# A change to a kernel

A Trainium2 kernel in raw Bass. Each change is traced through the code before it is run; then its result is given, and at the end why.

## The inputs

From the reference program:

~~~python
D_MODEL = 1024
BATCH = 1
SEQ = 512
DEPTH = 1
SB_HEADS = 8
SB_HEAD_DIM = 128
SB_WIDTH = SB_HEADS * SB_HEAD_DIM
SB_BLOCK = 128
GDN_HEADS = 8
GDN_HEAD_DIM = 128
GDN_WIDTH = GDN_HEADS * GDN_HEAD_DIM
GDN_CONV = 4
GDN_CHUNK = 64
PEER_HEADS = 8
PEER_N_KEYS = 128
PEER_N_EXPERTS = PEER_N_KEYS * PEER_N_KEYS
PEER_D_KEY = 256
PEER_HALF = PEER_D_KEY // 2
PEER_TOPK = 16
PEER_TOKEN_BLOCK = 128
IN_WIDTH = 3 * SB_WIDTH + 3 * GDN_WIDTH + GDN_WIDTH + 2 * GDN_HEADS + 2 * D_MODEL
EPS = 1e-6
N_MIXERS = 2
N_A_LAYERS = (DEPTH + N_MIXERS - 1) // N_MIXERS
N_B_LAYERS = DEPTH // N_MIXERS
A_HEADS = D_MODEL // 128
A_HEAD_DIM = 128
A_V_DIM = 128
Q_RANK = 256
KV_RANK = 256
IDX_HEADS = 8
IDX_DIM = 64
TOPK_MAX = 256
Q_BLOCK = 128
A_IN = Q_RANK + KV_RANK + IDX_DIM + IDX_HEADS
NUM_BUCKETS = 32
MAX_DISTANCE = 128
G_HEADS = 4
G_KD = D_MODEL // 2
G_VD = D_MODEL
G_DK = G_KD // G_HEADS
G_DV = G_VD // G_HEADS
G_RANK = 16
GATE_TAU = 16.0
CHUNK = 64
D_FF = 2816
CONV_WIDTH = 3
def setup_inputs(seed=0):
    out = dict(first_inputs(seed))
    for name, value in second_inputs(seed + 1).items():
        if name != "x":
            out[name + "_2"] = value
    return out
def setup_inputs(seed=0):
    import zlib
    import numpy as np
    out = dict(_drawn_inputs(seed))
    spreads = {}
    factors = {'sb_q_norm_w': 5.517,
     'sb_k_norm_w': 5.589,
     'gdn_out_norm_w': 3.811,
     'ffn_norm_w': 2.732,
     'rel_bias_2': 3.404,
     'a_g_cq_2': 3.614,
     'a_g_ckv_2': 3.582,
     'g_mix_2': 2.726,
     'f_conv_b_2': 7.211,
     'g_ffn_2': 3.005}
    for name, (base, spread) in spreads.items():
        noise = np.random.default_rng([zlib.crc32(name.encode()), seed]).standard_normal(out[name].shape)
        drawn = base * np.exp(spread * noise) if base else spread * noise
        out[name] = __import__('jax').numpy.asarray(drawn.astype(out[name].dtype))
    for name, factor in factors.items():
        out[name] = (out[name] * factor).astype(out[name].dtype)
    return out
~~~

## The kernel

This version passes the check below. Parts that the changes do not touch are left out, as marked.

~~~python
import numpy as np
import concourse.bass as bass
from concourse import mybir
from contextlib import ExitStack
F32 = mybir.dt.float32
F32R = mybir.dt.float32r
U32 = mybir.dt.uint32
ALU = mybir.AluOpType
ACT = mybir.ActivationFunctionType
AX = mybir.AxisListType
P = 128
S = 512
NT = S // P
D = 1024
KT = D // P
CH = 2048
# ... lines 17 to 29 left out
    def __init__(self, sem, by=1):
        self.sem, self.by, self.n, self.at, self.total = sem, by, 0, {}, 0
        Steps.every.append(self)
    def up(self, *key):
        self.n += self.by
        self.at[key] = self.n
        return self.sem, self.by
    def of(self, *key):
        return self.sem, self.at.get(key, 1) if Steps.counting else self.at[key]
    def end(self):
        return self.sem, self.total
class Ring:
    every = []
    def __init__(self, banks):
        self.banks, self.gone = banks, {}
        self.again()
        Ring.every.append(self)
    def again(self):
        self.n, self.holds, self.before, self.place = 0, {}, {}, {}
    def take(self, *key):
        i = self.n % len(self.banks)
        self.n += 1
        self.before[key], self.holds[i], self.place[key] = self.holds.get(i), key, self.banks[i]
        return self.banks[i]
    def bank(self, *key):
        return self.place[key]
    def out(self, steps, *key):
        got = steps.up(*key)
        self.gone[key] = (steps.sem, steps.n)
        return got
    def empty(self, *key):
        was = self.gone.get(self.before[key])
        return [was] if was else []
class Dry:
    def wait_ge(self, sem, value):
        pass
    def then_inc(self, sem, by):
        return self
# ... lines 68 to 72 left out
class Weights:
    def __init__(self, new, name, places, width=CH):
        self.places, self.items, self.parts, self.free = places, [], [], {}
# ... lines 76 to 80 left out
    def plan(self, *items):
        for kind, src, n in items:
            if kind == "parts":
                self.parts.append(len(self.items))
            self.items.append((kind, src, n))
        return self
    def tile(self, k):
        return self.raw[:, k % self.places, 0:self.items[k][2]]
    def dest(self, k):
        src, dst = self.items[k][1], self.tile(k)
        return dst.rearrange("p (a b) -> p a b", a=src.shape[1]) if len(src.shape) == 3 else dst
    def low(self, k):
        return self.lo_pool if k >= self.pool_from else self.lo_done
    def landed(self, k):
        return self.land[k % self.places].of(k)
    def pair(self, k):
        return [self.hl[self.parts.index(k) % 2][:, q, 0:self.items[k][2]] for q in range(2)]
    def used(self, k, steps, *key):
        self.free[k] = (steps, key)
# ... lines 100 to 105 left out
class New:
# ... lines 107 to 113 left out
    def sb(self, s, shape, dt=F32, scope=None):
        return (scope or self.scope).enter_context(self.nc.sbuf_tensor(self.name(s), shape, dt))
    def steps(self, stage):
        return [Steps(self.sem(f"{stage}_{q}_done")) for q in ("pe", "act", "dve", "pool")]
    def lands(self, s):
        return Steps(self.sem(s), 16)
def r32(ap):
    return ap.bitcast(F32)
def build(nc, a):
    ctx = ExitStack()
    new = New(nc, ctx)
    bank = ctx.enter_context(nc.psum_tensor("bank", [P, 8, 512], F32))
    banks = [bank[:, i, :] for i in range(8)]
# ... lines 127 to 131 left out
    x1 = new.sb("x1", [P, NT, D])
# ... lines 133 to 139 left out
    VO = a["vec_at"]
    vcol = lambda n, i=0, w=1: vec[:, VO[n] + i:VO[n] + i + w]
    blk = lambda t: slice(t * P, (t + 1) * P)
# ... lines 143 to 145 left out
    def fetch(e, W, k):
        if k >= len(W.items):
            return
        if k >= W.places:
            old = k - W.places
            e.wait_ge(*(W.low(old).of(old) if W.items[old][0] == "parts" else W.use_done(old)))
        e.dma_start(W.dest(k), W.items[k][1]).then_inc(*W.land[k % W.places].up(k))
    def split_hi(e, W, k):
        if k < len(W.items) and W.items[k][0] == "parts":
            e.wait_ge(*W.landed(k))
            if W.before(k) is not None:
                e.wait_ge(*W.use_done(W.before(k)))
            e.activation(W.pair(k)[0], W.tile(k), ACT.Copy).then_inc(*W.hi_done.up(k))
    def split_lo(e, W, k):
        if k < len(W.items) and W.items[k][0] == "parts":
            hi, lo = W.pair(k)
            e.wait_ge(*W.hi_done.of(k))
            e.tensor_tensor(lo, W.tile(k), r32(hi), ALU.subtract).then_inc(*W.low(k).up(k))
    def three(e, out, l, r, start, stop):
        e.matmul(out, l[0], r[0], start=start, stop=False)
        e.matmul(out, l[0], r[1], start=False, stop=False)
        return e.matmul(out, l[1], r[0], start=False, stop=stop)
    def proj_T(e, out, W, k, f):
        hi, lo = (x.rearrange("p (k f) -> p k f", k=KT) for x in W.pair(k))
        for kt in range(KT):
            i = three(e, out, (hi[:, kt, blk(f)], lo[:, kt, blk(f)]), (HH[:, kt, :], HL[:, kt, :]),
                      kt == 0, kt == KT - 1)
        return i
    def proj_rows(e, out, W, k, tb):
        hi, lo = (x.rearrange("p (k f) -> p k f", k=KT) for x in W.pair(k))
        for kt in range(KT):
# ... lines 177 to 179 left out
    def whole_T(e, out, w, f, src):
        for k in range(8):
            i = e.matmul(out, w[:, k, blk(f)], src(k), start=k == 0, stop=k == 7)
        return i
    def square_x(e, A, xs, tb):
        e.activation(xs[tb], x1[:, tb, :], ACT.Square, accum_out=small[:, tb:tb + 1]).then_inc(*A.up("ss", tb))
    def var_x(e, A, V, t0, n):
        e.wait_ge(*A.of("ss", t0 + n - 1))
        e.tensor_scalar(small[:, 4 + t0:4 + t0 + n], small[:, t0:t0 + n], 1.0 / D, EPS, ALU.mult,
                        ALU.add).then_inc(*V.up("var", t0))
    def root_x(e, A, V, t0, n):
        e.wait_ge(*V.of("var", t0))
        e.activation(small[:, 4 + t0:4 + t0 + n], small[:, 4 + t0:4 + t0 + n], ACT.Sqrt).then_inc(*A.up("root", t0))
    def scale_x(e, A, V, xs, t0, n):
        e.wait_ge(*A.of("root", t0))
        e.reciprocal(small[:, 4 + t0:4 + t0 + n], small[:, 4 + t0:4 + t0 + n]).then_inc(*V.up("rstd", t0))
        e.wait_ge(*V.of("rstd", t0))
        for tb in range(t0, t0 + n):
            e.tensor_scalar(xs[tb], x1[:, tb, :], small[:, 4 + tb:5 + tb], None,
                            ALU.mult).then_inc(*V.up("xs", tb))
    def turn_x(e, T, V, R, xs):
        for kt in range(KT):
            b = R.take("x", kt)
            for s in R.empty("x", kt):
                e.wait_ge(*s)
            for tb in range(NT):
                if kt == 0:
                    e.wait_ge(*V.of("xs", tb))
                i = e.transpose(b[:, blk(tb)], xs[tb][:, blk(kt)], ident)
            i.then_inc(*T.up("x", kt))
    def high_x(e, T, A, R, scale_of):
        for kt in range(KT):
            e.wait_ge(*T.of("x", kt))
            e.activation(HH[:, kt, :], R.bank("x", kt)[:, :], ACT.Copy,
                         scale=scale_of(kt)).then_inc(*A.up("hi", kt))
    def low_x(e, A, V, R, scale_of):
        for kt in range(KT):
            e.wait_ge(*A.of("hi", kt))
            e.scalar_tensor_tensor(out=HL[:, kt, :], in0=R.bank("x", kt)[:, :], scalar=scale_of(kt),
                                   in1=r32(HH[:, kt, :]), op0=ALU.mult,
                                   op1=ALU.subtract).then_inc(*R.out(V, "x", kt))
    def shifted_x(e, T, A, V, R, tmps, scale_of, bias_of):
        for kt in range(KT):
            e.wait_ge(*T.of("x", kt))
            if kt >= 2:
                e.wait_ge(*V.of("lo", kt - 2))
            e.activation(tmps[kt % 2], R.bank("x", kt)[:, :], ACT.Identity, scale=scale_of(kt),
                         bias=bias_of(kt)).then_inc(*R.out(A, "x", kt))
    def split_x(e, A, V, tmps):
        for kt in range(KT):
            e.wait_ge(*A.of("x", kt))
            e.tensor_copy(HH[:, kt, :], tmps[kt % 2]).then_inc(*V.up("hi", kt))
            e.wait_ge(*V.of("hi", kt))
            e.tensor_tensor(HL[:, kt, :], tmps[kt % 2], r32(HH[:, kt, :]),
                            ALU.subtract).then_inc(*V.up("lo", kt))
    def all_done(e, *stage):
        for steps in stage:
            if steps.total:
                e.wait_ge(*steps.end())
    mix = ExitStack()
    new.scope = mix
    W = Weights(new, "w", 3)
    W.hl = [new.sb(f"whl{i}", [P, 2, CH], F32R) for i in range(2)]
    for p in range(4):
# ... lines 244 to 253 stand in the diff
    R1 = Ring(banks)
    with ExitStack() as ph:
        xn = new.sb("xn", [P, NT, D], scope=ph)
        xs1 = [xn[:, tb, :] for tb in range(NT)]
    def sp_norm1(e):
        for tb in range(NT):
            e.dma_start(x1[:, tb, :], a["x"][0, blk(tb), :]).then_inc(*x_land[tb].up("x"))
        e.dma_start(cst[:, :, :], a["consts"]).then_inc(*c_land.up("c"))
        e.dma_start(vec[:, 0:a["vecs"].shape[1]], a["vecs"]).then_inc(*v_land.up("v"))
        for k in range(3):
            fetch(e, W, k)
    def act_norm1(e):
        T, A, V, G = N1
        for tb in range(NT):
            e.wait_ge(*x_land[tb].of("x"))
            square_x(e, A, xs1, tb)
        root_x(e, A, V, 0, NT)
        e.wait_ge(*v_land.of("v"))
        high_x(e, T, A, R1, lambda kt: vcol("mix_norm_w", kt))
    def dve_norm1(e):
        T, A, V, G = N1
# ... lines 275 to 280 left out
        T, A, V, G = N1
# ... lines 282 to 286 left out
    cin = [new.sb(f"cin{i}", [P, S + 3]) for i in range(2)]
    qkv = [[new.sb(f"gq{i}", [P, S]) for i in range(8)]]
    GP = new.steps("gdn_proj")
    def pe_gdn_proj(e, R, g, seg):
        T, A, V, G = GP
        if seg < 8:
            k = 12 + 4 * g + seg // 2
            if seg % 2 == 0:
                e.wait_ge(*W.low(k).of(k))
# ... lines 296 to 298 left out
            proj_T(e, b[:, :], W, k, seg % 2).then_inc(*T.up("gp", g, seg))
            if seg % 2:
                W.used(k, T, "gp", g, seg)
        if seg in (11, 13):
            for f in range(2):
# ... lines 304 to 308 left out
                e.matmul(b[:, :], ones, cin[f][:, 3:], start=True, stop=True).then_inc(*T.up("gn", g, i))
    def act_gdn_proj(e, R, g, seg):
        T, A, V, G = GP
        Q = qkv[g % 2]
        if seg < 8:
# ... lines 314 to 316 left out
            if seg >= 6:
                if g >= 2:
                    e.wait_ge(*GH[2].of("og", 2 * (g - 2) + seg % 2))
                e.activation(Q[seg][:, :], R.bank("gp", g, seg)[:, :], ACT.Copy).then_inc(*R.out(A, "gp", g, seg))
            else:
# ... lines 322 to 327 left out
                e.activation(cin[seg % 2][:, 3:], R.bank("gp", g, seg)[:, :],
                             ACT.Copy).then_inc(*R.out(A, "gp", g, seg))
# ... lines 330 to 333 left out
        if seg in (10, 12):
            for f in range(2):
# ... lines 336 to 338 left out
                e.activation(cin[f][:, 3:], Q[i][:, :], ACT.Square).then_inc(*A.up("sq", g, i))
        if seg in (11, 13):
            e.preload_act_table_set(LN_SET)
            for f in range(2):
# ... lines 343 to 347 left out
                e.activation(cin[f][:, 3:], cin[f][:, 3:], ACT.Exp, scale=-0.5).then_inc(*A.up("rs", g, i))
    def dve_gdn_proj(e, R, g, seg):
        T, A, V, G = GP
# ... lines 351 to 353 left out
        if seg < 6:
            c, at = cin[seg % 2], ((seg // 2) * 8 + g * 2 + seg % 2) * 4
            if g >= 2:
                e.wait_ge(*GH[2].of("og", 2 * (g - 2) + seg % 2))
# ... lines 358 to 361 left out
            e.scalar_tensor_tensor(out=Q[seg][:, :], in0=c[:, 1:S + 1], scalar=vcol("conv", at + 1),
                                   in1=Q[seg][:, :], op0=ALU.mult, op1=ALU.add).then_inc(*V.up("cv1", g, seg))
# ... lines 364 to 379 left out
    SB = new.steps("sb")
# ... lines 381 to 386 left out
        new.scope = ph
# ... lines 388 to 400 left out
    new.scope = mix
    def pe_sb_norm(e, pair, wi):
        T, A, V, G = SB
# ... lines 404 to 409 left out
        T, A, V, G = SB
# ... lines 411 to 417 left out
        T, A, V, G = SB
# ... lines 419 to 424 left out
    def pe_sb_proj(e, pair, seg):
        T, A, V, G = SB
# ... lines 427 to 438 left out
        elif seg < 6:
# ... lines 440 to 445 left out
            for i in range(2):
                last = proj_rows(e, b[:, i * 256:(i + 1) * 256], W, k, 2 * half + i)
# ... lines 448 to 453 left out
        T, A, V, G = SB
# ... lines 455 to 489 left out
        T, A, V, G = SB
# ... lines 491 to 523 left out
        T, A, V, G = SB
# ... lines 525 to 544 left out
        T, A, V, G = SB
# ... lines 546 to 561 left out
        T, A, V, G = SB
# ... lines 563 to 575 left out
        T, A, V, G = SB
# ... lines 577 to 580 left out
        T, A, V, G = SB
# ... lines 582 to 605 left out
        T, A, V, G = SB
# ... lines 607 to 627 left out
        T, A, V, G = SB
# ... lines 629 to 661 left out
        for pair in range(4):
# ... lines 663 to 676 left out
        for pair in range(4):
# ... lines 678 to 688 left out
        T, A, V, G = GP
# ... lines 690 to 693 left out
        for pair in range(4):
# ... lines 695 to 705 left out
        for pair in range(4):
# ... lines 707 to 716 left out
        for pair in range(4):
# ... lines 718 to 724 left out
    GH = new.steps("gdn")
# ... lines 726 to 729 left out
    o_gd = new.sb("o_gd", [P, 8, S])
    with ExitStack() as ph:
        new.scope = ph
# ... lines 733 to 736 left out
    new.scope = mix
# ... lines 738 to 740 left out
        T, A, V, G = GH
# ... lines 742 to 860 left out
        T, A, V, G = GH
# ... lines 862 to 892 left out
    def dve_gdn_head(e, h, seg):
        T, A, V, G = GH
# ... lines 895 to 922 left out
        if 3 <= seg < 3 + 2 * LV:
# ... lines 924 to 930 left out
            else:
                if l < LV - 1:
                    e.wait_ge(*T.of("x", h, l))
                    e.tensor_tensor(B["X"][:, :, :], B["X"][:, :, :], in4(R3.bank("x", h, l)),
                                    ALU.subtract).then_inc(*R3.out(V, "x", h, l))
                e.wait_ge(*T.of("xt", h, l))
                e.tensor_tensor(B["XT"][:, :, :], B["XT"][:, :, :], in4(R3.bank("xt", h, l)),
                                ALU.subtract).then_inc(*R3.out(V, "xt", h, l))
        if 16 <= seg < 24:
            tb, second = divmod(seg - 16, 2)
            s, vn = St[f], B["L"][:, tb, :]
            if tb and not second:
                e.wait_ge(*T.of("sv", h, tb))
                e.tensor_tensor(vn, vn, R3.bank("sv", h, tb)[:, 0:P], ALU.subtract).then_inc(*R3.out(V, "sv", h, tb))
            if second and tb < NT - 1:
# ... lines 946 to 949 left out
                else:
                    e.scalar_tensor_tensor(out=s[:, :], in0=s[:, :], scalar=B["EG"][:, tb, P - 1:P], in1=b[:, 0:P],
                                           op0=ALU.mult, op1=ALU.add).then_inc(*R3.out(V, "ss", h, tb))
        if seg == 24:
# ... lines 954 to 959 left out
            e.tensor_tensor(o, o, head_q(h)[3][:, :], ALU.mult).then_inc(*V.up("og", h))
    def pool_gdn_head(e, h, seg):
        T, A, V, G = GH
# ... lines 963 to 969 left out
        if seg == 1:
# ... lines 971 to 973 left out
            e.tensor_tensor(B["X"][:, :, :], B["X"][:, :, :], cb("ident"), ALU.add).then_inc(*G.up("X", h))
# ... lines 975 to 977 left out
            e.tensor_tensor(B["XT"][:, :, :], B["XT"][:, :, :], cb("ident"), ALU.add).then_inc(*G.up("XT", h))
# ... lines 979 to 1003 left out
                dve_gdn_head(e, 2 * g + 1, seg)
                if g < 3:
                    dve_gdn_proj(e, R3, g + 1, seg)
    def pool_gdn(e):
        all_done(e, *SB[0:4], *os_land)
        for g in range(4):
            for seg in range(3):
                pool_gdn_head(e, 2 * g, seg)
                pool_gdn_head(e, 2 * g + 1, seg)
    def sp_gdn(e):
        for g in range(1, 4):
            for seg in range(8):
# ... lines 1016 to 1095 stand in the diff
            e.wait_ge(*A.of("cond"))
        e.wait_ge(*aw_land[m % 3].of(m))
        e.scalar_tensor_tensor(out=xn2[:, m % 3, :], in0=xn2[:, m % 3, :], scalar=1.0, in1=cond, op0=ALU.mult,
                               op1=ALU.mult, accum_out=modT[:, m:m + 1]).then_inc(*V.up("mod", m))
    def sp_mod(e, m):
        if m < 48:
            if m >= 3:
                e.wait_ge(*MG[2].of("mod", m - 3))
            e.dma_start(xn2[:, m % 3, :], a["ada_rows"][m]).then_inc(*aw_land[m % 3].up(m))
# ... lines 1105 to 1123 stand in the diff
        for i, (sc, g) in enumerate(((8, "g_mix"), (32, "g_ffn"))):
# ... lines 1125 to 1152 stand in the diff
            fetch(e, W, 30 + 2 * s)
            fetch(e, W, 31 + 2 * s)
# ... lines 1155 to 1162 stand in the diff
    adram = a["act_scratch"]
    exps = ExitStack()
    new.scope = exps
    DT = 3 * P
    ur = new.sb("ur", [P, 3, D])
    uhl = [new.sb(f"uhl{i}", [P, 2, D], F32R) for i in range(3)]
    ag = [new.sb(f"ag{i}", [P, DT]) for i in range(3)]
    u_land = [new.lands("u_land") for _ in range(3)]
    ag_saved = [new.lands("ag_saved") for _ in range(3)]
    ag_land = [new.lands("ag_land") for _ in range(3)]
    UP = new.steps("up")
    stored = [j for j in range(P) if j % 4 != 3]
# ... lines 1175 to 1179 left out
    def sp_u(e, n):
        if n < P:
            if n >= 3:
                e.wait_ge(*u_low(n - 3).of("lo", n - 3))
            e.dma_start(ur[:, n % 3, :], a["peer_u"][turn[n]]).then_inc(*u_land[n % 3].up(n))
    def act_u_hi(e, n):
        T, A, V, G = UP
        if n < P:
# ... lines 1188 to 1190 left out
            e.activation(uhl[n % 3][:, 0, :], ur[:, n % 3, :], ACT.Copy).then_inc(*A.up("hi", n))
    def u_lo(e, n):
        T, A, V, G = UP
        if n < P:
            e.wait_ge(*A.of("hi", n))
            e.tensor_tensor(uhl[n % 3][:, 1, :], ur[:, n % 3, :], r32(uhl[n % 3][:, 0, :]),
                            ALU.subtract).then_inc(*u_low(n).up("lo", n))
    def pe_up(e, R, n):
        T, A, V, G = UP
        hi, lo = uhl[n % 3][:, 0, :], uhl[n % 3][:, 1, :]
# ... lines 1201 to 1203 left out
        e.wait_ge(*u_low(n).of("lo", n))
        for kt in range(KT):
# ... lines 1206 to 1209 left out
        T, A, V, G = UP
# ... lines 1211 to 1219 left out
        T, A, V, G = UP
# ... lines 1221 to 1247 left out
        T, A, V, G = GA
# ... lines 1249 to 1255 left out
    def dve_sums(e, t):
        T, A, V, G = GA
# ... lines 1258 to 1263 left out
        for n in (2 * t, 2 * t + 1):
            e.wait_ge(*(V.of("ax0", t) if n % 2 else V.of("w", t)))
            e.scalar_tensor_tensor(out=x, in0=gs[:, n % 4, D:2 * D], scalar=ga[:, n:n + 1],
                                   in1=x, op0=ALU.mult,
                                   op1=ALU.add).then_inc(*(V.up("ax", t) if n % 2 else V.up("ax0", t)))
# ... lines 1269 to 1273 left out
        T, A, V, G = GA
# ... lines 1275 to 1283 left out
        new.scope = ph
# ... lines 1285 to 1301 left out
    new.scope = exps
# ... lines 1303 to 1310 left out
        T, A, V, G = Q
# ... lines 1312 to 1319 left out
        T, A, V, G = Q
# ... lines 1321 to 1330 left out
    def pe_route(e):
        T, A, V, G = Q
# ... lines 1333 to 1345 left out
        for tb in range(3):
# ... lines 1347 to 1349 left out
            for i in range(3):
                last = e.transpose(b[:, blk(i)], e16[:, i, tb, :, :].rearrange("p a b -> p (a b)"), ident)
            last.then_inc(*T.up("eT", tb))
    def act_queries(e, c):
        T, A, V, G = Q
# ... lines 1355 to 1360 left out
        T, A, V, G = Q
# ... lines 1362 to 1368 left out
        T, A, V, G = Q
# ... lines 1370 to 1405 left out
        for tb in range(3):
# ... lines 1407 to 1426 left out
        T, A, V, G = Q
# ... lines 1428 to 1446 left out
            e.tensor_scalar(cc[:, 0, :, :], ii[:, :, :], 4, None, ALU.logical_shift_right).then_inc(*V.up("hi", c))
            e.tensor_scalar(cc[:, 1, :, :], ii[:, :, :], 15, None, ALU.bitwise_and).then_inc(*V.up("lo", c))
# ... lines 1449 to 1476 left out
    def pool_route(e):
        T, A, V, G = Q
# ... lines 1479 to 1483 left out
        for c in range(8):
            k = c % 2
            lo = lambda n: u_lo(e, 8 * c + n)
# ... lines 1487 to 1550 left out
        new.scope = ph
# ... lines 1552 to 1555 left out
    new.scope = exps
# ... lines 1557 to 1565 left out
        T, A, V, G = GT
# ... lines 1567 to 1577 left out
        T, A, V, G = GT
# ... lines 1579 to 1588 left out
        T, A, V, G = GT
# ... lines 1590 to 1605 left out
        T, A, V, G = GT
# ... lines 1607 to 1625 left out
        T, A, V, G = GT
# ... lines 1627 to 1643 left out
        T, A, V, G = GT
# ... lines 1645 to 1660 left out
        new.scope = ph
# ... lines 1662 to 1665 left out
    new.scope = exps
# ... lines 1667 to 1685 left out
    def pe_experts(e):
        T, A, V, G = DN
# ... lines 1688 to 1690 left out
        for j in range(P):
# ... lines 1692 to 1696 left out
            for tb in range(3):
                for dh in range(2):
                    dl = slice(dh * 512, dh * 512 + 512)
# ... lines 1700 to 1707 left out
        T, A, V, G = DN
# ... lines 1709 to 1721 left out
        for tb in (3, 0, 1, 2):
# ... lines 1723 to 1726 left out
    def dve_experts(e):
        T, A, V, G = DN
# ... lines 1729 to 1755 left out
        for tb in range(3):
            e.wait_ge(*T.of("sum", tb))
            for dh in range(2):
                xv = x1[:, tb, dh * 512:dh * 512 + 512]
# ... lines 1760 to 1769 left out
        T, A, V, G = DN
# ... lines 1771 to 1787 left out
    new.scope = ffn
# ... lines 1789 to 1801 left out
    new.scope = ph6
# ... lines 1803 to 1812 left out
    with ExitStack() as ph:
        new.scope = ph
        WI = Weights(new, "wi", 3).plan(("parts", a["a_w_in"][0], CH), ("parts", a["a_w_in"][1], CH),
# ... lines 1816 to 1825 left out
    def pe_dsa_in(e):
        T, A, V, G = DS
# ... lines 1828 to 1835 left out
        for c, (c0, n) in enumerate(IN_COLS):
            e.wait_ge(*WI.low(c).of(c))
            for t2 in range(2):
# ... lines 1839 to 1841 left out
                for i in range(2):
                    last = proj_rows(e, b[:, i * 256:i * 256 + n], WI, c, 2 * t2 + i)
# ... lines 1844 to 1850 left out
        for kt in range(2):
# ... lines 1852 to 1868 left out
        for tb in range(NT):
            i = e.transpose(b[:, blk(tb)], kd[:, tb, :, :].rearrange("p a b -> p (a b)"), ident)
        i.then_inc(*T.up("ki"))
    def act_dsa_in(e):
        T, A, V, G = DS
        all_done(e, *DN, *GA)
        for i in range(4):
            e.wait_ge(*T.of("gt", i))
            e.activation(gtr[:, i // 2, (i % 2) * 512:(i % 2 + 1) * 512], R8.bank("gt", i)[:, :],
                         ACT.Copy).then_inc(*R8.out(A, "gt", i))
        split_hi(e, WI, 0)
        for c, (c0, n) in enumerate(IN_COLS):
            split_hi(e, WI, c + 1)
            for t2 in range(2):
                e.wait_ge(*T.of("in", c, t2))
                e.activation(crow[:, 2 * t2:2 * t2 + 2, c0:c0 + n], in2(R8.bank("in", c, t2))[:, :, 0:n],
                             ACT.Copy).then_inc(*R8.out(A, "in", c, t2))
# ... lines 1886 to 1895 left out
        e.activation(hb[:, :], R8.bank("rel")[0:8, 0:384], ACT.Copy).then_inc(*R8.out(A, "rel"))
        for kt in range(2):
            e.wait_ge(*T.of("cq", kt))
            e.activation(cqT[:, kt, :], R8.bank("cq", kt)[:, :], ACT.Copy,
                         scale=vcol("a_g_cq", kt)).then_inc(*R8.out(A, "cq", kt))
            e.wait_ge(*T.of("ck", kt))
            e.activation(ckT[:, kt, :], R8.bank("ck", kt)[:, :], ACT.Copy).then_inc(*R8.out(A, "ck", kt))
        e.wait_ge(*T.of("ki"))
        e.activation(kiT[:, :], R8.bank("ki")[:, :], ACT.Copy).then_inc(*R8.out(A, "ki"))
    def dve_dsa_in(e):
        T, A, V, G = DS
# ... lines 1907 to 1913 left out
        for c in range(3):
            split_lo(e, WI, c + 1)
            if c < 2:
                e.wait_ge(*A.of("sq", c, NT - 1))
                e.tensor_scalar(ssq[:, c, :], ssq[:, c, :], 1.0 / 256, EPS, ALU.mult, ALU.add).then_inc(*V.up("var", c))
# ... lines 1919 to 1932 left out
    def sp_dsa_in(e):
        T, A, V, G = DS
# ... lines 1935 to 1940 left out
        for k in range(4):
            fetch(e, W3, k)
# ... lines 1943 to 1946 left out
        for dl in range(2):
            e.dma_start(hank[:, :, dl, :], bass.AP(tensor=bs.tensor, offset=P * dl, ap=[[1, P], [384, 8], [1, P]])
                        ).then_inc(*hk_land.up("hk", dl))
    DX = new.steps("dsa2")
    R9 = Ring(banks)
    moff = [0, 128, 384, 768]
    mw = [128, 256, 384, 512]
    qi = new.sb("qi", [P, 4, S], scope=ph6)
    ql = new.sb("ql", [P, 4, S], scope=ph6)
    rl = [new.sb(f"rl{i}", [P, S], scope=ph6) for i in range(3)]
    m8 = new.sb("m8", [P, NT, 8], scope=ph6)
    LN = [dict(PT=new.sb("PT", [P, NT, S], scope=ph6), lm=[new.sb("lm", [P, S], scope=ph6) for _ in range(2)],
               ol=new.sb("ol", [P, 2, S], scope=ph6), bm=[new.sb("bm", [P, 256], scope=ph6) for _ in range(2)],
               st=new.sb("st", [P, 4, NT], scope=ph6)) for _ in range(2)]
# ... lines 1961 to 1966 stand in the diff
    def pe_dsa_head(e, h, seg):
        T, A, V, G = DX
        r = LN[h % 2]
        if seg < 2 * NT:
            tb, second = (seg + 1) // 2, (seg % 2 == 0 and seg > 0)
        if seg in (0, 1, 3, 5):
            tb = (seg + 1) // 2
            N = mw[tb]
            b = R9.take("sc", h, tb)
            for s in R9.empty("sc", h, tb):
                e.wait_ge(*s)
            e.wait_ge(*A.of("ql", h, 1))
# ... lines 1979 to 2000 left out
        if seg == 10:
# ... lines 2002 to 2004 left out
            e.wait_ge(*W3.landed(W_UV))
# ... lines 2006 to 2009 left out
    def act_dsa_head(e, h, seg):
        T, A, V, G = DX
# ... lines 2012 to 2019 left out
        if seg in (2, 4, 6, 7):
# ... lines 2021 to 2024 left out
            e.activation(r["PT"][:, 0:tb + 1, blk(tb)], R9.bank("pt", h, tb)[:, 0:mw[tb]].rearrange(
                "p (a c) -> p a c", c=P), ACT.Copy).then_inc(*R9.out(A, "pt", h, tb))
        if seg in (8, 9):
            e.wait_ge(*T.of("ol", h, seg - 8))
            e.activation(r["ol"][:, seg - 8, :], R9.bank("ol", h, seg - 8)[:, :],
                         ACT.Copy).then_inc(*R9.out(A, "ol", h, seg - 8))
        if seg == 10:
            e.wait_ge(*T.of("ov", h))
            e.activation(oT[:, h, :], R9.bank("ov", h)[:, :], ACT.Copy).then_inc(*R9.out(A, "ov", h))
    def dve_dsa_head(e, h, seg):
        T, A, V, G = DX
# ... lines 2036 to 2066 left out
        T, A, V, G = DX
# ... lines 2068 to 2077 left out
    def pe_dsa(e):
        T, A, V, G = DX
# ... lines 2080 to 2090 left out
        for tb in range(1, NT):
# ... lines 2092 to 2129 left out
        for pair in range(4):
# ... lines 2131 to 2134 left out
        for h2 in range(2):
            for c in range(4):
# ... lines 2137 to 2143 left out
                for i in range(2):
                    for k in range(8):
                        last = e.matmul(b[:, i * 256:(i + 1) * 256], oT[:, k, blk(2 * h2 + i)],
                                        rows8(W3.tile(W_O + c))[:, k, :], start=k == 0, stop=k == 7)
# ... lines 2148 to 2152 left out
        T, A, V, G = DX
# ... lines 2154 to 2158 left out
        for tb in range(1, NT):
# ... lines 2160 to 2181 left out
        for pair in range(4):
# ... lines 2183 to 2185 left out
        for h2 in range(2):
# ... lines 2187 to 2192 left out
        T, A, V, G = DX
        all_done(e, *DS, hk_land)
        n = 0
        for tb in range(1, NT):
# ... lines 2197 to 2221 left out
        for pair in range(4):
# ... lines 2223 to 2225 left out
        for h2 in range(2):
# ... lines 2227 to 2233 left out
                e.tensor_tensor(tm, in2(R9.bank("wo", h2, c)), gtr[:, 0, c * 256:(c + 1) * 256].unsqueeze(1)
                                .broadcast_to([P, 2, 256]), ALU.mult).then_inc(*R9.out(V, "wo", h2, c))
# ... lines 2236 to 2238 left out
    def pool_dsa(e):
        T, A, V, G = DX
        all_done(e, *DS, hk_land)
        for tb in range(1, NT):
# ... lines 2243 to 2251 left out
        for pair in range(4):
# ... lines 2253 to 2255 left out
        for h2 in range(2):
            for c in range(4):
                xv = x1[:, 2 * h2:2 * h2 + 2, c * 256:(c + 1) * 256]
                tm = LN[0]["lm"][c % 2][:, :].rearrange("p (a c) -> p a c", a=2)
                e.wait_ge(*V.of("wo", h2, c))
                e.tensor_tensor(xv, xv, tm, ALU.add).then_inc(*G.up("wo", h2, c))
# ... lines 2262 to 2269 left out
        new.scope = ph
# ... lines 2271 to 2276 left out
    new.scope = ffn
# ... lines 2278 to 2284 left out
    def pe_ffn(e):
        T, A, V, G = FF
# ... lines 2287 to 2298 left out
        for c in range(NF // 2):
            k = W_OUT + c
            e.wait_ge(*W3.low(k).of(k))
            hi, lo = (x.rearrange("p (k f) -> p k f", k=2) for x in W3.pair(k))
            for tiles, tbs in down_order(c):
                for tb in tbs:
                    for dh in range(2):
                        dl = slice(dh * 512, (dh + 1) * 512)
# ... lines 2307 to 2314 left out
    def act_ffn(e):
        T, A, V, G = FF
# ... lines 2317 to 2340 left out
        for tb in range(NT):
            e.wait_ge(*V.of("x", tb))
            e.activation(xo[tb], x1[:, tb, :], ACT.Square, accum_out=small[:, tb:tb + 1]).then_inc(*A.up("ss", tb))
            root_x(e, A, V, tb, 1)
    def dve_ffn(e):
        T, A, V, G = FF
# ... lines 2347 to 2350 left out
        for c in range(NF // 2):
            split_lo(e, W3, W_IN + 2 * c + 1)
            for f in range(2):
# ... lines 2354 to 2360 left out
                e.scalar_tensor_tensor(out=cv[f][:, :], in0=uc[f][:, 1:S + 1], scalar=vcol("f_conv", at + 1),
                                       in1=cv[f][:, :], op0=ALU.mult, op1=ALU.add).then_inc(*V.up("conv1", c, f))
                e.wait_ge(*V.of("conv1", c, f))
                e.scalar_tensor_tensor(out=cv[f][:, :], in0=uc[f][:, 2:S + 2], scalar=vcol("f_conv", at + 2),
                                       in1=cv[f][:, :], op0=ALU.mult, op1=ALU.add).then_inc(*V.up("conv", c, f))
# ... lines 2366 to 2371 left out
        def g_lo(i):
            e.wait_ge(*A.of("g", i))
            e.tensor_tensor(ghl[i % 3][:, 1, :], gT[:, i, :], r32(ghl[i % 3][:, 0, :]),
                            ALU.subtract).then_inc(*V.up("g", i))
# ... lines 2376 to 2382 left out
        for tb in range(NT + 1):
            if tb < NT:
                e.wait_ge(*T.of("acc", NF - 1, tb))
                for dh in range(2):
                    sl = slice(dh * 512, dh * 512 + 512)
                    e.tensor_tensor(xo[tb][:, sl], acc(tb, dh)[:, :], gtr[:, 1, sl],
                                    ALU.mult).then_inc(*V.up("gated", tb, dh))
                    e.wait_ge(*V.of("gated", tb, dh))
# ... lines 2391 to 2401 left out
        T, A, V, G = FF
# ... lines 2403 to 2406 left out
        for tb in range(NT):
# ... lines 2408 to 2433 left out
    def vector_program(e):
        dve_norm1(e)
        dve_sb(e)
        dve_gdn(e)
        dve_merge(e)
        dve_route(e)
        dve_gates(e)
        dve_experts(e)
        dve_dsa_in(e)
        dve_dsa(e)
        dve_ffn(e)
    def gpsimd_program(e):
# ... lines 2446 to 2452 stand in the diff
        pool_dsa(e)
    def sync_program(e):
        sp_norm1(e)
        sp_sb(e)
        sp_gdn(e)
        sp_merge(e)
        sp_route(e)
        sp_gates(e)
        sp_experts(e)
        sp_dsa_in(e)
        sp_dsa(e)
        sp_ffn(e)
# ... lines 2465 to 2468 left out
    for steps in Steps.every:
        steps.total, steps.n = steps.n, 0
# ... lines 2471 to 2487 left out
def constants():
# ... lines 2489 to 2498 left out
    return np.ascontiguousarray(np.stack([c[n].astype(np.float32) for n in CONSTS], 1))
def buckets():
    n = np.maximum(255 - np.arange(384), 0)
    ratio = np.log(np.maximum(n, 1).astype(np.float32) / 16) / np.float32(np.log(8.0))
    large = 16 + (ratio * 16).astype(np.int32)
    b = np.where(n < 16, n, np.minimum(large, 31))
    return (np.arange(32)[:, None] == b[None, :]).astype(np.float32)
def prepare(I):
    I = {k: np.asarray(v) for k, v in I.items()}
    o = {"consts": constants(), "x": I["x"]}
    w = I["w_in"][0]
    big = np.concatenate([w[:, 0:7168], w[:, 7184:9232]], 1)
    o["w_in"] = cols(big)
# ... lines 2512 to 2519 stand in the diff
    ks = np.stack([I["peer_keys1"][0], I["peer_keys2"][0]])
    o["keys"] = np.ascontiguousarray(ks.transpose(3, 0, 1, 2).reshape(P, 2, 8 * P))
    u = I["peer_u"][0].reshape(P, P, KT, P)
    o["peer_u"] = np.ascontiguousarray(u.transpose(1, 3, 2, 0).reshape(P, P, D))
    o["peer_v"] = I["peer_v"][0].reshape(P, P, D)
    vs = [("mix_norm_w", vecT(I["mix_norm_w"][0])), ("ffn_norm_w", vecT(I["ffn_norm_w"][0])),
          ("sb_q_norm_w", vecT(I["sb_q_norm_w"][0])), ("sb_k_norm_w", vecT(I["sb_k_norm_w"][0])),
          ("gdn_out_norm_w", vecT(I["gdn_out_norm_w"][0])),
          ("conv", I["gdn_conv_w"][0].reshape(4, 24, P).transpose(2, 1, 0).reshape(P, 96))]
    vs += [("ada_b", vecT(I["ada_b_2"][0])), ("g_mix", vecT(I["g_mix_2"][0])),
           ("g_ffn", vecT(I["g_ffn_2"][0])), ("a_g_cq", vecT(I["a_g_cq_2"][0]))]
    fc = np.concatenate([I["f_conv_w_2"][0], I["f_conv_b_2"]], 0)
    vs.append(("f_conv", fc.reshape(4, 22, P).transpose(2, 1, 0).reshape(P, 88)))
    o["ada_rows"] = np.ascontiguousarray(I["ada_w_2"][0].T.reshape(48, P, D))
    o["c_b"] = np.ascontiguousarray(np.broadcast_to(I["c_2"][0], (P, D)))
    wi = I["a_w_in_2"][0]
# ... lines 2536 to 2554 left out
def kernel(**inputs):
# ... lines 2556 to 2565 left out
    a["o_scratch"] = nc.dram_tensor("o_scratch", (8, P, S), F32, kind="Internal").ap()
# ... lines 2567 to 2571 left out
~~~

## The check

Each version is built for the chip and then run in the instruction-level simulator with its race detector on. The run must end, and the outputs must be finite and agree with the reference within bounds. A version can fail by a data race, a semaphore race, a deadlock, NaN or inf, wrong values, a read of memory that it has not written, or a refusal by the build. The simulator fills memory that was never written with NaN and refuses most reads of bytes that still belong to an earlier tile.

## Change 1, to the kernel above

~~~diff
--- before.py
+++ after.py
@@ -244,10 +244,10 @@
         W.plan(*[("parts", a["w_in"][b + p], CH) for b in (0, 4, 8)])
     for p in range(4):
         W.plan(*[("parts", a["w_in"][b + p], CH) for b in (12, 16, 20, 24)])
-    for c in range(4):
-        for b, n in ((28, "w_branch_sb"), (32, "w_branch_gdn")):
-            W.plan(("parts", a["w_in"][b + c], CH), ("whole", a[n][c], CH))
-    W.plan(*[("whole", a["w_out"][c], CH) for c in range(3)])
+    for b, n in ((28, "w_branch_sb"), (32, "w_branch_gdn")):
+        for c in range(4):
+            W.plan(("parts", a["w_in"][b + c], CH), ("parts", a[n][c], CH))
+    W.plan(*[("parts", a["w_out"][c], CH) for c in range(4)])
     x_land = [new.lands("x_land") for _ in range(NT)]
     c_land, v_land = new.lands("consts_land"), new.lands("vecs_land")
     N1 = new.steps("norm1")
@@ -1016,80 +1016,108 @@
                 sp_gdn_proj(e, g, seg)
     MG = new.steps("merge")
     R4 = Ring(banks)
+    R4x = Ring(banks)
     o_land = new.lands("o_land")
-    wo_land = new.lands("wo_land")
+    cond_land = new.lands("cond_land")
+    aw_land = [new.lands("aw_land") for _ in range(3)]
     o_sb = qkv[0]
     with ExitStack() as ph:
         new.scope = ph
-        mg = new.sb("mg", [P, 8, S])
+        hl8 = [new.sb(f"hl8{i}", [P, 8, S], F32R) for i in range(2)]
         gt = [new.sb(f"gt{i}", [P, S]) for i in range(4)]
-        yt = [new.sb(f"yt{i}", [P, S]) for i in range(4)]
         xn2 = new.sb("xn2", [P, NT, D])
         xs2 = [xn2[:, tb, :] for tb in range(NT)]
-    cond, cond_land = xn2[:, 3, :], new.lands("cond_land")
-    aw_land = [new.lands("aw_land") for _ in range(3)]
     new.scope = mix
-    wo3 = o_gd[:, 0:4, :].rearrange("p a b -> p (a b)")
-    rows8 = lambda w: w.rearrange("p (k f) -> p k f", k=8)
-    def wo_tile(c):
-        return rows8(W.tile(44 + c) if c < 3 else wo3)
+    yt = [cin[f][:, 0:S] for f in range(2)]
+    cond = xn2[:, 3, :]
+    W_OUT1 = 44
+    total = lambda tb, dh: banks[tb * 2 + dh]
+    mg = [o_sb[i][:, :] for i in range(8)]
+    whole = [mg, [o_gd[:, j, :] for j in range(8)], mg]
+    two_parts = lambda j: [x[:, j, :] for x in hl8]
+    def act_high(e, n, j):
+        e.activation(hl8[0][:, j, :], whole[n][j], ACT.Copy).then_inc(*MG[1].up("high", n, j))
+    def dve_low(e, n, j):
+        T, A, V, G = MG
+        e.wait_ge(*A.of("high", n, j))
+        if n and j == 0:
+            e.wait_ge(*T.of("y", 4 * n - 1, 1))
+        e.tensor_tensor(hl8[1][:, j, :], whole[n][j], r32(hl8[0][:, j, :]), ALU.subtract).then_inc(*V.up("low", n, j))
     def pe_merge(e):
         T, A, V, G = MG
         all_done(e, *GH)
-        for c in range(4):
-            for br in range(2):
-                k = 28 + 4 * c + 2 * br
-                e.wait_ge(*W.low(k).of(k))
-                for f in range(2):
-                    b = R4.take("g", c, 2 * br + f)
-                    for s in R4.empty("g", c, 2 * br + f):
-                        e.wait_ge(*s)
-                    proj_T(e, b[:, :], W, k, f).then_inc(*T.up("g", c, 2 * br + f))
-                W.used(k, T, "g", c, 2 * br + 1)
-                e.wait_ge(*W.landed(k + 1))
-                e.wait_ge(*o_land.of("o", 7))
-                for f in range(2):
-                    i = 2 * br + f
-                    b = R4.take("y", c, i)
-                    for s in R4.empty("y", c, i):
-                        e.wait_ge(*s)
-                    whole_T(e, b[:, :], rows8(W.tile(k + 1)), f,
-                            lambda j: (o_gd[:, j, :] if br else o_sb[j][:, :])).then_inc(*T.up("y", c, i))
-                W.used(k + 1, T, "y", c, 2 * br + 1)
-        e.wait_ge(*G.of("mg", 3, 1))
-        for h2 in range(2):
-            for c in range(4):
-                b = R4.take("wo", h2, c)
-                for s in R4.empty("wo", h2, c):
-                    e.wait_ge(*s)
-                if h2 == 0:
-                    e.wait_ge(*(W.landed(44 + c) if c < 3 else wo_land.of("wo3")))
-                for i in range(2):
-                    for k in range(8):
-                        last = e.matmul(b[:, i * 256:(i + 1) * 256], mg[:, k, blk(2 * h2 + i)], wo_tile(c)[:, k, :],
-                                        start=k == 0, stop=k == 7)
-                last.then_inc(*T.up("wo", h2, c))
-        turn_x(e, T, V, R4, xs2)
+        for s in range(8):
+            br, kg = s // 4, 28 + 2 * s
+            e.wait_ge(*W.low(kg).of(kg))
+            for f in range(2):
+                b = R4.take("g", s, f)
+                for x in R4.empty("g", s, f):
+                    e.wait_ge(*x)
+                proj_T(e, b[:, :], W, kg, f).then_inc(*T.up("g", s, f))
+            W.used(kg, T, "g", s, 1)
+            e.wait_ge(*W.low(kg + 1).of(kg + 1))
+            e.wait_ge(*V.of("low", br, 7))
+            hi, lo = (x.rearrange("p (k f) -> p k f", k=KT) for x in W.pair(kg + 1))
+            for f in range(2):
+                b = R4.take("y", s, f)
+                for x in R4.empty("y", s, f):
+                    e.wait_ge(*x)
+                for j in range(KT):
+                    i = three(e, b[:, :], (hi[:, j, blk(f)], lo[:, j, blk(f)]), two_parts(j), j == 0, j == KT - 1)
+                i.then_inc(*T.up("y", s, f))
+            W.used(kg + 1, T, "y", s, 1)
+        e.wait_ge(*V.of("y", 7, 1))
+        for m in range(4):
+            k = W_OUT1 + m
+            e.wait_ge(*W.low(k).of(k))
+            e.wait_ge(*V.of("low", 2, 2 * m + 1))
+            hi, lo = (x.rearrange("p (k f) -> p k f", k=2) for x in W.pair(k))
+            for tb in range(NT):
+                for dh in range(2):
+                    dl = slice(dh * 512, dh * 512 + 512)
+                    for i in range(2):
+                        kt = 2 * m + i
+                        n = three(e, total(tb, dh)[:, :], [x[:, blk(tb)] for x in two_parts(kt)],
+                                  (hi[:, i, dl], lo[:, i, dl]), kt == 0, kt == KT - 1)
+                if m == 3:
+                    n.then_inc(*T.up("wo", 3, tb))
+            if m < 3:
+                n.then_inc(*T.up("wo", m, 3))
+            W.used(k, T, "wo", m, 3)
+        turn_x(e, T, V, R4x, xs2)
     def act_merge(e):
         T, A, V, G = MG
         all_done(e, *GH)
+        split_hi(e, W, 29)
+        for j in range(8):
+            e.wait_ge(*o_land.of("o", j))
+            act_high(e, 0, j)
         e.wait_ge(*cond_land.of("c"))
         e.activation(cond, cond, ACT.Silu).then_inc(*A.up("cond"))
-        for c in range(4):
-            for br in range(2):
-                for f in range(2):
-                    i = 2 * br + f
-                    e.wait_ge(*T.of("g", c, i))
-                    if c:
-                        e.wait_ge(*V.of("y", c - 1, i))
-                    e.activation(gt[i][:, :], R4.bank("g", c, i)[:, :], ACT.Sigmoid).then_inc(*R4.out(A, "g", c, i))
-                split_hi(e, W, 28 + 4 * c + 2 * br + 2)
-        for h2 in range(2):
-            e.wait_ge(*V.of("wo", h2, 3))
-            for tb in (2 * h2, 2 * h2 + 1):
-                square_x(e, A, xs2, tb)
-            root_x(e, A, V, 2 * h2, 2)
-        high_x(e, T, A, R4, lambda kt: vcol("ffn_norm_w", kt))
+        for s in range(8):
+            for f in range(2):
+                e.wait_ge(*T.of("g", s, f))
+                if s >= 2:
+                    e.wait_ge(*V.of("y", s - 2, f))
+                e.activation(gt[2 * (s % 2) + f][:, :], R4.bank("g", s, f)[:, :],
+                             ACT.Sigmoid).then_inc(*R4.out(A, "g", s, f))
+            split_hi(e, W, 28 + 2 * s + 2)
+            split_hi(e, W, 28 + 2 * s + 3)
+            if s == 3:
+                e.wait_ge(*T.of("y", 3, 1))
+                for j in range(8):
+                    act_high(e, 1, j)
+        e.wait_ge(*T.of("y", 7, 1))
+        for j in range(8):
+            e.wait_ge(*V.of("mg", j))
+            act_high(e, 2, j)
+        split_hi(e, W, W_OUT1 + 2)
+        split_hi(e, W, W_OUT1 + 3)
+        for tb in range(NT):
+            e.wait_ge(*V.of("x", tb))
+            square_x(e, A, xs2, tb)
+            root_x(e, A, V, tb, 1)
+        high_x(e, T, A, R4x, lambda kt: vcol("ffn_norm_w", kt))
     def dve_mod(e, m):
         T, A, V, G = MG
         if m == 0:
@@ -1105,19 +1133,34 @@
     def dve_merge(e):
         T, A, V, G = MG
         all_done(e, *GH)
-        for c in range(4):
-            for br in range(2):
-                split_lo(e, W, 28 + 4 * c + 2 * br + 2)
-                for f in range(2):
-                    i = 2 * br + f
-                    if c:
-                        e.wait_ge(*G.of("mg", c - 1, f))
-                    e.wait_ge(*A.of("g", c, i))
-                    e.wait_ge(*T.of("y", c, i))
-                    e.tensor_tensor(yt[i][:, :], gt[i][:, :], R4.bank("y", c, i)[:, :],
-                                    ALU.mult).then_inc(*R4.out(V, "y", c, i))
-                for m in range(6 * (2 * c + br), 6 * (2 * c + br) + 6):
-                    dve_mod(e, m)
+        split_lo(e, W, 29)
+        for j in range(8):
+            dve_low(e, 0, j)
+        for s in range(8):
+            br, c = divmod(s, 4)
+            split_lo(e, W, 28 + 2 * s + 2)
+            for m in range(6 * s, 6 * s + 3):
+                dve_mod(e, m)
+            for f in range(2):
+                g, y, dst = gt[2 * (s % 2) + f][:, :], R4.bank("y", s, f)[:, :], mg[2 * c + f]
+                e.wait_ge(*A.of("g", s, f))
+                e.wait_ge(*T.of("y", s, f))
+                e.tensor_tensor(yt[f] if br else dst, g, y, ALU.mult).then_inc(*R4.out(V, "y", s, f))
+                if br:
+                    e.wait_ge(*V.of("y", s, f))
+                    e.tensor_tensor(dst, dst, yt[f], ALU.add).then_inc(*V.up("mg", 2 * c + f))
+            split_lo(e, W, 28 + 2 * s + 3)
+            if s == 3:
+                for j in range(8):
+                    dve_low(e, 1, j)
+            for m in range(6 * s + 3, 6 * s + 6 if s < 7 else 6 * s + 3):
+                dve_mod(e, m)
+        for j in range(8):
+            dve_low(e, 2, j)
+        split_lo(e, W, W_OUT1 + 2)
+        split_lo(e, W, W_OUT1 + 3)
+        for m in range(45, 48):
+            dve_mod(e, m)
         e.wait_ge(*V.of("mod", 47))
         e.tensor_tensor(modT[:, :], modT[:, :], vcol("ada_b", 0, 48), ALU.add).then_inc(*V.up("modT"))
         e.wait_ge(*V.of("modT"))
@@ -1125,28 +1168,24 @@
             e.tensor_scalar(ab[:, i, :], modT[:, sc:sc + 8], 1.0, None, ALU.add).then_inc(*V.up("ab1", i))
             e.wait_ge(*V.of("ab1", i))
             e.tensor_tensor(ab[:, i, :], ab[:, i, :], vcol(g, 0, 8), ALU.mult).then_inc(*V.up("ab", i))
-        for h2 in range(2):
-            for c in range(4):
-                xv = x1[:, 2 * h2:2 * h2 + 2, c * 256:(c + 1) * 256]
-                e.wait_ge(*T.of("wo", h2, c))
-                e.tensor_tensor(xv, xv, in2(R4.bank("wo", h2, c)), ALU.add).then_inc(*R4.out(V, "wo", h2, c))
-            var_x(e, A, V, 2 * h2, 2)
-            scale_x(e, A, V, xs2, 2 * h2, 2)
-        low_x(e, A, V, R4, lambda kt: vcol("ffn_norm_w", kt))
-    def pool_merge(e):
-        T, A, V, G = MG
-        all_done(e, *GH)
-        for c in range(4):
-            for f in range(2):
-                e.wait_ge(*V.of("y", c, f))
-                e.wait_ge(*V.of("y", c, 2 + f))
-                e.tensor_tensor(mg[:, 2 * c + f, :], yt[f][:, :], yt[2 + f][:, :], ALU.add).then_inc(*G.up("mg", c, f))
+        for tb in range(NT + 1):
+            if tb < NT:
+                e.wait_ge(*T.of("wo", 3, tb))
+                for dh in range(2):
+                    xv = x1[:, tb, dh * 512:dh * 512 + 512]
+                    n = e.tensor_tensor(xv, xv, total(tb, dh)[:, :], ALU.add)
+                n.then_inc(*V.up("x", tb))
+                var_x(e, A, V, tb, 1)
+            if tb:
+                scale_x(e, A, V, xs2, tb - 1, 1)
+        low_x(e, A, V, R4x, lambda kt: vcol("ffn_norm_w", kt))
     def sp_merge(e):
         T, A, V, G = MG
+        e.wait_ge(*GH[2].of("og", 5))
+        for h in range(8):
+            e.dma_start(o_sb[h][:, :], a["o_scratch"][h]).then_inc(*o_land.up("o", h))
         all_done(e, *GH)
         e.dma_start(cond, a["c_b"]).then_inc(*cond_land.up("c"))
-        for h in range(8):
-            e.dma_start(o_sb[h][:, :], a["o_scratch"][h]).then_inc(*o_land.up("o", h))
         for m in range(3):
             sp_mod(e, m)
         for s in range(8):
@@ -1155,8 +1194,7 @@
             for m in range(6 * s + 3, 6 * s + 9):
                 sp_mod(e, m)
         fetch(e, W, 46)
-        e.wait_ge(*T.of("y", 3, 3))
-        e.dma_start(wo3, a["w_out"][3]).then_inc(*wo_land.up("wo3"))
+        fetch(e, W, 47)
     mix.close()
     ffn = ExitStack()
     new.scope = ffn
@@ -1961,6 +1999,7 @@
     QL = [[oT[:, h, :] for h in range(8)], [qi[:, h, :] for h in range(4)] + [ql[:, h, :] for h in range(4)]]
     xs6 = [LN[i]["PT"][:, 2 * j:2 * j + 2, :].rearrange("p a b -> p (a b)") for i in range(2) for j in range(2)]
     tmps6 = [LN[i]["ol"][:, 0, :] for i in range(2)]
+    rows8 = lambda w: w.rearrange("p (k f) -> p k f", k=8)
     W_QI, W_UQ, W_UK, W_UV, W_O = 0, 1, 2, 3, 4
     far_of = lambda tb: mw[tb] - min(mw[tb], 256)
     HSEG = 2 * NT + 4
@@ -2446,7 +2485,6 @@
         e.wait_ge(*c_land.of("c"))
         pool_sb(e)
         pool_gdn(e)
-        pool_merge(e)
         pool_route(e)
         pool_gates(e)
         pool_experts(e)
@@ -2512,8 +2550,9 @@
     o["w_ba"] = np.ascontiguousarray(w[:, 7168:7184].reshape(KT, P, 16).transpose(1, 0, 2))
     o["a_log_b"] = np.ascontiguousarray(np.broadcast_to(I["gdn_a_log"], (P, 8)))
     o["dt_b"] = np.ascontiguousarray(np.broadcast_to(I["gdn_dt_bias"], (P, 8)))
-    for n in ("w_branch_sb", "w_branch_gdn", "w_out"):
+    for n in ("w_branch_sb", "w_branch_gdn"):
         o[n] = cols(I[n][0])
+    o["w_out"] = np.ascontiguousarray(I["w_out"][0].reshape(4, 2, P, D).transpose(0, 2, 1, 3).reshape(4, P, CH))
     o["peer_w_q"] = cols(I["peer_w_q"][0], P)
     o["uv"] = np.concatenate([I["peer_u"][0], I["peer_v"][0]], 1)
     o["ffn_norm_b"] = np.ascontiguousarray(np.broadcast_to(I["ffn_norm_w"][0], (P, D)))
~~~

### Trace

1. The diff, in its order.
   - Plan hunk: W items 28 to 43 become "parts" throughout (w_in and branch weights alternating), and items 44 to 47 are w_out "parts".
   - Merge buffers: `hl8` (2 x [P,8,S] F32R, 32 KiB per partition) replaces `mg` (16 KiB) and four `yt` (8 KiB). `yt` becomes views of `cin`, `mg` becomes `o_sb`, and a ring `R4x` is added.
   - `pe_merge`, `act_merge`, `dve_merge`: split operands, sums over all eight banks, per-tb norm.
   - `pool_merge` is removed.
   - `sp_merge`: o_scratch loads move ahead of `all_done`, and `fetch(e, W, 47)` replaces the wo3 load.
   - `rows8` moves, and the host layout of w_out changes.

2. Weight pairs. Every item up to 47 is "parts", so item k has parts index k and pair k % 2. Item 28 uses pair 0 and 29 uses pair 1. At s=0, ACT does `split_hi` of 30 after the use of 28, which is `T.up("g", 0, 1)`, then 31 after the use of 29, `T.up("y", 0, 1)`. At s=7 it reaches 44 and 45, and 46 and 47 follow the loop. DVE keeps the same order. The split of 28 lies in omitted lines; the old code also began at 30 here. Nothing in the printed part conflicts.

3. Could the fetches and splits wait on each other for ever? SP at s fetches 30+2s (waits for the low part of 27+2s, done by DVE at s-2) and 31+2s (low part of 28+2s, done at s-1). DVE's mods 6s to 6s+2 were issued by SP at s-1, and 6s+3 onward follow the fetches at s. At s=7, `sp_mod` for 45 to 47 waits for mods 42 to 44, which DVE runs in its first group. `fetch(e, W, 46)` needs the low part of 43 and 47 that of 44, both done before `split_lo(e, W, W_OUT1 + 2)`. No cycle appears.

4. PSUM. R4 hands out g0, g1, y0, y1 per s, so s=0 takes banks 0 to 3, s=1 takes 4 to 7, and s=2 meets `R4.empty`. The totals take all eight banks after `e.wait_ge(*V.of("y", 7, 1))`; DVE's y step waited for `A.of("g", s, f)`, so ACT's reads are covered too. R4x begins without holders: does `turn_x` overwrite a total still being read? At kt 0 it waits for `V.of("xs", tb)` for all four tb, and xs 3 follows x 3 on DVE, which read banks 6 and 7. The accumulation group starts at kt 0 and stops at kt 7 within each bank, with no other group between. Closed.

5. `hl8` reuse. `act_high(e, 1, j)` follows `T.of("y", 3, 1)`, so PE has finished branch 0, and those matmuls waited for `V.of("low", 0, 7)`, so DVE's reads of the high part are also behind. `dve_low` repeats the PE wait at j=0 for n=1 and n=2. The third use waits for y 7,1 and for each `V.of("mg", j)`. Writing `mg` into `o_sb` at s=0 comes after all eight `dve_low(e, 0, j)`, each of which waited for ACT's read. Closed.

6. `gt` and `yt`. gt index 2*(s%2)+f is rewritten after `V.of("y", s - 2, f)`. `yt[f]` is read by the mg add after `V.of("y", s, f)`, and the next write follows mod 6s+6, whose load SP issued after waiting for mod 6s+3, a DVE step behind that add. `cin` belongs to the projection of GDN, behind `all_done(e, *GH)`. All tensor_tensor operands here include at most one PSUM input.

7. The early o_scratch load. `e.wait_ge(*GH[2].of("og", 5))` precedes writes into `qkv[0]`. With `Q = qkv[g % 2]`, heads 4 and 5 are the last on set 0, and heads 6 and 7 use set 1, so the destination looks free. Its source saves are covered through `pool_gdn`, which waits for `os_land` before the work that og 5 rests on; the intervening lines are partly omitted.

8. Completion of these loads. The eight DMAs run as
   `for h in range(8): e.dma_start(o_sb[h][:, :], a["o_scratch"][h]).then_inc(*o_land.up("o", h))`
   with no wait between them. `o_land = new.lands("o_land")` is one Steps with one semaphore and by=16, so the recorded values are 16, 32, 48, up to 128. The old consumer waited only for `o_land.of("o", 7)`, 128, which needs every increment. The new consumer is
   `for j in range(8): e.wait_ge(*o_land.of("o", j))`, then `act_high(e, 0, j)`.
   For j=0 the wait is for 16, for j=3 it is 64, and only j=7 waits for 128.

9. Can other increments meet those waits? Each DMA posts up to 16 separate increments, one per DMA engine as its share lands. The Trainium skill's DMA page states that engines finish independently, that completion is not FIFO per issuing engine, and that two DMAs in flight on one semaphore can let a wait pass before the earlier one has landed. For example, 15 increments of load 0 plus one of load 1 make 16 while some partitions of `o_sb[0]` are still old. Does anything order them? SP has no wait inside the loop. ACT's `all_done(e, *GH)` makes it likely that the early loads have landed, since they are issued after og 5, but no GH step waits for these DMAs. So nothing orders them. The same code elsewhere gives in-flight loads separate semaphores, as `x_land` per tb and `aw_land` per slot do.

10. Remaining places. `cond` uses slot 3 of `xn2` and is finished by mod 47 before `square_x` writes it. `rows8` is bound before any body runs in the later stage. The w_out reshape gives item m rows 256m to 256m+255 as two k tiles of D, matching `"p (k f) -> p k f", k=2`. SBUF grows 8 KiB in this phase; the total cannot be formed from the printed lines.

11. Weighing. The arithmetic and buffer reuse hold where visible. The partial-count waits on `o_land` rest on a semaphore that eight concurrent DMAs increment, and that holds on every schedule because nothing separates the loads. The accompanying stale read of `o_sb` is only a possible consequence; the ambiguous wait itself is the fault to be reported first. A semaphore race is the forecast.

Verdict before the run: it fails with a semaphore race (chance of passing: 8 in 100).

### Result

The version failed with a semaphore race.

~~~text
SemaphoreRace: Activation (I-15451) waits for semaphore $135 o_land_118 >= 16, which can be met by SP (I-25628) (incremented it to 16) and also by SP (I-25635) (incremented it to 128): on hardware the wait may pass after either.
~~~

## Trying a fix

Steps 8 and 9 found it: Activation's wait for 16 on $135 `o_land_118` is `o_land.of("o", 0)`, and SP's eight unordered loads carry that semaphore to 128. Only the full 128 identifies landed loads; one wait for it, before the loop, needs no further semaphores.

~~~diff
--- before.py
+++ after.py
@@ -1090,6 +1090,6 @@
         all_done(e, *GH)
         split_hi(e, W, 29)
+        e.wait_ge(*o_land.of("o", 7))
         for j in range(8):
-            e.wait_ge(*o_land.of("o", j))
             act_high(e, 0, j)
         e.wait_ge(*cond_land.of("c"))
~~~

The wait for 128 counts every increment of all eight loads, so none can stand in for another, and every `act_high(e, 0, j)` follows it. SP issues all the loads without waiting on this stage, so no cycle arises. No semaphore or memory is added. The remaining risk is a fault hidden behind the first: an early load into `qkv[0]` meeting a left-out read, or the new arithmetic missing its bounds. Chance of passing: 84 in 100.

The patched version deadlocked.

~~~text
DeadlockException: Deadlock detected!
simulate(): machine quiescent with 64 timeline(s) still parked — deadlock:
  core 0 I-15586: parked on DeviceAcquire { device: Engine { engine: Activation, component: WAIT_STAGE }, role: OTHER, parts: DeviceParts { mask: 65535, mode: 0 } }
  core 0 I-15586: parked on SemWait { wait: SyncWait { sync_type: semaphore, id: 133, ant_name: Some("merge_dve_done_116"), wait_mode: sem_ge_imm, wait_value: Some(118), wait_reg: None }, receive_overhead_ns: 8 }
  core 0 I-15588: parked on DeviceAcquire { device: Engine { engine: Activation, component: WAIT_STAGE }, role: OTHER, parts: DeviceParts { mask: 65535, mode: 0 } }
  core 0 I-15590: parked on DeviceAcquire { device: Engine { engine: Activation, component: WAIT_STAGE }, role: OTHER, parts: DeviceParts { mask: 65535, mode: 0 } }
[cut]
~~~

### A second try, on top of the first

The first fault is gone: no race on `o_land` is reported, and a deadlock that it hid now shows. The printed part, which is cut, has Activation's I-15586 waiting for 118 on `merge_dve_done_116`. The counting pass puts modulation's last step at 101; sums, norms and scaling end at 117, and `low_x` takes 118 through `R.out(V, "x", kt)`. `n.then_inc(*V.up("x", tb))` had recorded key ("x", 0) at 102, so `low_x` overwrites it. `V.of("x", 0)` in `act_merge` therefore asks for 118, while `var_x` and `root_x` hold DVE back until Activation has squared row block 0: a cycle. Keys 1 to 3 collide likewise. The residual sums need their own key, at producer and consumer; changing `low_x` would touch other stages.

~~~diff
--- before.py
+++ after.py
@@ -1115,5 +1115,5 @@
         split_hi(e, W, W_OUT1 + 3)
         for tb in range(NT):
-            e.wait_ge(*V.of("x", tb))
+            e.wait_ge(*V.of("resid", tb))
             square_x(e, A, xs2, tb)
             root_x(e, A, V, tb, 1)
@@ -1175,5 +1175,5 @@
                     xv = x1[:, tb, dh * 512:dh * 512 + 512]
                     n = e.tensor_tensor(xv, xv, total(tb, dh)[:, :], ALU.add)
-                n.then_inc(*V.up("x", tb))
+                n.then_inc(*V.up("resid", tb))
                 var_x(e, A, V, tb, 1)
             if tb:
~~~

With a key of their own, the sums for `tb` 0 to 3 are waited for at 102, 104, 108 and 112, each ahead of the DVE step that needs Activation's square. The cycle opens and no count changes. No other printed merge key is recorded twice on one engine. The rest of the merge has not been shown to run, so a hidden race or wrong values past this point remain possible, though the visible buffer reuse is ordered. Chance of passing: 84 in 100.

The patched version passed the check.

The run confirms both causes: the wait for 128 and the key `resid` stand together in the passing version, which was not run on a chip. `resid` was not run without the first patch. The two edits cure their faults. In the second try's account, `root_x` is Activation's own step: what holds DVE back is the wait for `ss` in `var_x`, and after it the wait for `root` in `scale_x`. The single wait gives up the overlap of `act_high(e, 0, 0)` with loads 1 to 7, which a semaphore per load would keep. The passing run does not settle every value on other schedules.

## Why change 1 failed

The deciding rule rests on the Trainium skill's DMA page: where several loads are in flight on one semaphore with nothing ordering them, a wait on that semaphore shows that one of them has landed only at their full count. Before the change `pe_merge` waited for `o_land.of("o", 7)`, the full count, so sharing the semaphore was harmless.

The second fault has its own rule: in `Steps`, `self.at[key] = self.n` keeps one count per key, so a key raised twice on one engine sends another engine's wait for it to the later count, as the wait for 118 shows. The old merge raised its sums through `R4.out(V, "wo", h2, c)`, a key that `low_x` does not use.

On a chip `act_high` could read stale parts of `o_sb`, as that page reports for such sharing on trn2. For this kernel that is not run, and the earlier `all_done(e, *GH)` makes it less likely.

The trace in hindsight. Step 8 found the partial waits and step 9 decided the case; both hold. The trace missed a second fault in the printed code, the key `("x", tb)` that `dve_merge` and `low_x` both raise on the same V. The first race hid it, and the run after the first try showed it as a deadlock. Step 3 looked for a cycle among fetches, splits and mods only, and step 4 placed `xs 3` after `x 3` on DVE without comparing the keys that ACT waits for. Steps 2 and 7 rested partly on left-out lines (the split of item 28; the GDN work behind og 5), as did step 9's claim that no GH step waits for these loads. The race report confirms that the increment to 128 is not ordered after the wait at 16, nor after the increments which that wait counts. The patched version passed with those other places untouched, so the check found no fault in them.

To carry over. When a change replaces one wait for the final count with waits for partial counts, check whether several DMAs are in flight on that semaphore. Where the uncounted increments are ordered neither after the wait nor after the increments it counts, a wait on that semaphore shows that any particular load has landed only at the total of those DMAs. Check also that a new step's key is not raised again by a shared helper on the same engine.
